# A change to a kernel

A Trainium2 kernel in raw Bass. Each change is traced through the code before it is run; then its result is given, and at the end why.

## The inputs

From the reference program:

~~~python
D_MODEL = 1024
BATCH = 1
SEQ = 1024
DEPTH = 1
DEC_BATCH = 8
DEC_SEQ = 4
PAST_LEN = 512
PAGE_SIZE = 128
ATT_HEADS = 4
QK_DIM = D_MODEL // (4 * ATT_HEADS)
QK2 = 2 * QK_DIM
V_DIM = 2 * QK_DIM
Q_W = ATT_HEADS * QK2
ATT_W = ATT_HEADS * V_DIM
POOL_WINDOWS = (2, 4, 8, 16)
POOL_GROUPS = len(POOL_WINDOWS)
POOL_GW = D_MODEL // (2 * POOL_GROUPS)
POOL_W = POOL_GROUPS * POOL_GW
POOL_PAD = max(POOL_WINDOWS) - 1
MIX_W = ATT_W + POOL_W
IN_W = 2 * Q_W + ATT_W + POOL_W
REL_BUCKETS = 32
REL_MAX_DIST = 128
Q_BLOCK = 128
PEER_HEADS = 8
PEER_KEYS = 128
PEER_EXPERTS = PEER_KEYS * PEER_KEYS
PEER_QDIM = 256
PEER_HALF = PEER_QDIM // 2
PEER_TOPK = 16
PEER_BLOCK = 128
PLE_DIM = 256
NEG_INF = -1e30
EPS = 1e-6
kernel_name = 'hymba_diffattn_pool_peer_decode_step'
~~~

The reference program's inputs, by name, type and shape:

~~~text
x_prompt: float32 [1, 1024, 1024]
x_sample: float32 [8, 4, 1024]
cache_k: float32 [1, 40, 128, 4, 128]
cache_v: float32 [1, 40, 128, 4, 128]
page_table: int32 [8, 4]
state_pool: float32 [1, 8, 15, 512]
p_prompt: float32 [1, 1, 1024, 256]
p_sample: float32 [1, 8, 4, 256]
norm_attn_g: float32 [1, 1024]
w_in: float32 [1, 1024, 2048]
lambda_q1: float32 [1, 64]
lambda_k1: float32 [1, 64]
lambda_q2: float32 [1, 64]
lambda_k2: float32 [1, 64]
subln_g: float32 [1, 128]
rel_bias: float32 [32, 4]
pool_w: float32 [1, 4, 128, 128]
pool_scale: float32 [1, 512]
w_out: float32 [1, 1024, 1024]
norm_ffn_g: float32 [1, 1024]
peer_wq: float32 [1, 1024, 2048]
peer_keys: float32 [1, 8, 2, 128, 128]
peer_u: float32 [1, 16384, 1024]
peer_v: float32 [1, 16384, 1024]
norm_pl_g: float32 [1, 1024]
w_pl: float32 [1, 256, 1024]
w_pl_gate: float32 [1, 1024, 1024]
final_norm_g: float32 [1024]
~~~

## The kernel

This version passes the check below. Parts that the changes do not touch are left out, as marked.

~~~python
from contextlib import ExitStack
import numpy as np
import concourse.bass as bass
from concourse import mybir
D = 1024
T = 128
SEQ = 1024
NT = SEQ // T
DB, DS = 8, 4
NS = DB * DS
PAST, PAGE = 512, 128
NPG = PAST // PAGE
H = 4
QK = 64
HV = 128
W4 = 512
# ... lines 17 to 22 stand in the diff
EPS = 1e-6
NEG = -1e30
LAM_INIT = 0.2
SCALE = QK ** -0.5
FMAX = -3.0e38
# ... lines 28 to 33 stand in the diff
PT_P = 9
# ... lines 35 to 41 stand in the diff
    ds = bass.ds
    x1_d = nc.dram_tensor("x1_scratch", ((NT + 1) * T, D), f32, kind="Internal").ap()
    strip_h = nc.dram_tensor("strip_scratch", (H * T * STRIP,), f32, kind="Internal")
    strip_d = strip_h.ap()
    def strip_view(offset, dims):
        return bass.AP(tensor=strip_d.tensor, offset=offset, ap=dims)
    with ExitStack() as whole:
        def sb(name, shape, dt=f32, stack=whole):
            return stack.enter_context(nc.sbuf_tensor(name, shape, dt))
        def sem(name):
            return whole.enter_context(nc.semaphore(name))
        big = sb("big", [T, KD, 2048])
        mid = sb("mid", [T, KD, D])
        ring = sb("ring", [T, RING, 2 * D])
        ident = sb("ident", [T, T])
# ... lines 57 to 88 left out
        with ExitStack() as first:
            def fb(name, shape, dt=f32):
                return sb(name, shape, dt, first)
            xt = fb("xt", [T, 2, D])
# ... lines 93 to 100 left out
            avs = fb("avs", [T, W4])
# ... lines 102 to 120 left out
        with ExitStack() as second:
            def gb(name, shape, dt=f32):
                return sb(name, shape, dt, second)
            xn_next = gb("xn_next", [T, D])
            xn_cur = gb("xn_cur", [T, D])
# ... lines 126 to 131 left out
            diag = gb("diag", [T, RING, T])
            x2T = gb("x2T", [T, KD, T])
# ... lines 134 to 137 left out
            idx = gb("idx", [T, 2, TOPK], i32)
            gate = gb("gate", [T, 2, TOPK])
            ex = gb("ex", [T, 2, TOPK])
            hdot = gb("hdot", [T, 2, TOPK])
            hgelu = gb("hgelu", [T, 2, TOPK])
            sc_sb = gb("sc_sb", [T, 256])
            sc_lo = sg[:, 0:256]
            cand = sg[:, 256:512]
            cand_lo = sc_sb
            top1 = gb("top1", [T, 2, TOPK])
            ind1 = gb("ind1", [T, 2, TOPK], u32)
            ind1f = gb("ind1f", [T, 2, TOPK])
            top2 = gb("top2", [T, TOPK])
            ind2 = gb("ind2", [T, TOPK], u32)
# ... lines 152 to 157 stand in the diff
        NS3, RT3, R3 = 6, 7, 8
        NTOP, ESUM, EREC = 10, 12, 14
        sc = whole.enter_context(nc.psum_tensor("sc", [T, 4, 512], f32))
# ... lines 161 to 169 left out
        bias_in = sem("bias_in")
        gain_ready = sem("gain_ready")
# ... lines 172 to 181 stand in the diff
        pb_ready = [sem(f"proj_ready{i}") for i in range(2)]
        pb_free = [sem(f"proj_free{i}") for i in range(2)]
# ... lines 184 to 192 left out
        o_root = sem("o_root")
        o_norm = sem("o_norm")
# ... lines 195 to 201 stand in the diff
        page_idx = sem("page_idx")
        page_in = [sem(f"page_in{i}") for i in range(RING)]
# ... lines 204 to 220 left out
        g_in = sem("g_in")
# ... lines 222 to 234 left out
        idx_ready = sem("idx_ready")
        gathered = [sem(f"gathered{i}") for i in range(RING)]
        slot_free = sem("slot_free")
        dots_done = sem("dots_done")
        gelu_done = sem("gelu_done")
        diag_ready = sem("diag_ready")
# ... lines 241 to 249 left out
        sig_ready = sem("sig_ready")
        sig_read = sem("sig_read")
# ... lines 252 to 256 left out
        def hold(eng, s, value):
            eng.wait_ge(s, value)
            eng.sem_inc(turns, 1)
# ... lines 260 to 281 left out
        SI = NT // 2
# ... lines 283 to 288 left out
        def _(sp):
# ... lines 290 to 297 left out
            ):
                sp.dma_start(dst, src).then_inc(const_in, 16)
            sp.dma_start(mid[0:BUCKETS + 1, 0:2, 0:768],
                         c_onehot.rearrange("p (a b) -> p a b", b=768)).then_inc(onehot_in, 16)
            sp.dma_start(xt[:, 0, :], x[0:T, :]).then_inc(x_in[0], 16)
            for c in range(4):
# ... lines 304 to 306 left out
                if c == 0:
                    sp.dma_start(xt[:, 1, :], x[T:2 * T, :]).then_inc(x_in[1], 16)
# ... lines 309 to 322 left out
            with sp.Fori(1, NT // 2) as i:
                for par in range(2):
# ... lines 325 to 328 left out
                    sp.wait_ge(x1_out[par], i * 16)
# ... lines 330 to 333 left out
            sp.dma_start(bandc, c_bands[SEQ - T:SEQ, :].rearrange("p (g t) -> p g t", g=H)
                         ).then_inc(band_in, 16)
            sp.wait_ge(x1_out[0], 16 * SI)
            sp.dma_start(xt[0:NS, 0, :], xs).then_inc(x_in[0], 16)
            sp.wait_ge(av_done, H * NT + H)
            sp.dma_start(st_sb[0:DB * PAD, :], state).then_inc(st_in, 16)
            near0 = SPAN + T - 1 - T
            with nc.allow_non_contiguous_dma(reason="small bias tables"):
                for h in range(H):
                    sp.dma_start(b_raw[:, h * DS:(h + 1) * DS],
                                 strip_view(h * T * STRIP + near0, [[1, T], [STRIP - 1, DS]]),
                                 allow_slow_non_contiguous=True).then_inc(bT_in, 16)
                    for b in range(DB):
# ... lines 347 to 361 stand in the diff
                if hp >= 2:
                    sp.wait_ge(wk_ready[1], hp - 1)
                sp.dma_start(wq_st[:, hp % 2, :], wq_t[hp * T:(hp + 1) * T, :]).then_inc(wq_in[hp % 2], 16)
            sp.dma_start(xn_next[:, :], x1_d[0:T, :]).then_inc(xn_in, 16)
# ... lines 366 to 371 stand in the diff
            for c in range(2):
                sp.dma_start(mid[:, :, c * W4:(c + 1) * W4],
                             w_gate[:, c * W4:(c + 1) * W4].rearrange("(k p) n -> p k n", p=T)
                             ).then_inc(gate_w_in, 16)
            sp.dma_start(p_sb[:, :, :], p_t[:, 0:T].rearrange("(k p) n -> p k n", p=T)).then_inc(p_in, 16)
            with sp.Fori(0, NT) as t:
                sp.wait_ge(xn_moved, t + 1)
                sp.dma_start(xn_next[:, :], x1_d[ds(t * T + T, T), :]).then_inc(xn_in, 16)
# ... lines 380 to 384 left out
                sp.dma_start(x2[:, :], x1_d[ds(t * T + T, T), :]).then_inc(x1_in, 16)
            sp.wait_ge(y_ready, NT + 1)
            sp.dma_start(y_s, x2[0:NS, :]).then_inc(y_out, 16)
# ... lines 388 to 398 stand in the diff
                    b, m = proj(i, par, K_)
                    hold(pool, pb_free[b], m + 2)
                    pool.dma_start(nk_p[rows, :], k_sb).then_inc(k_out, 16)
                    b, m = proj(i, par, V_)
                    hold(pool, pb_free[b], m + 2)
                    pool.dma_start(nv_p[rows, :], vals[:, ds(i * 2 + par, 1), :].rearrange(
                        "p a b -> p (a b)")).then_inc(v_out, 16)
                    for c in range(2):
                        b, m = proj(i, par, WO + c)
                        hold(pool, pb_free[b], m + 2)
                    pool.dma_start(x1_d[rows, :], xt[:, par, :]).then_inc(x1_out[par], 16)
            pool.dma_start(npool_p, u_sb[T - PAD:T, 1, :]).then_inc(new_rows_out, 16)
            b, m = proj(SI, 0, K_)
            pool.wait_ge(pb_free[b], m + 2)
            pool.dma_start(nk_s, k_sb[0:NS, :]).then_inc(k_out, 16)
# ... lines 414 to 416 left out
            b, m = proj(SI, 0, U_)
            pool.wait_ge(pb_free[b], m + 2)
            pool.dma_start(npool_s[:, PAD - DS:PAD, :], u_sb[0:NS, 0, :]).then_inc(new_rows_out, 16)
            pool.wait_ge(page_idx, 1)
            pool.wait_ge(av_done, H * NT + H)
            for n in range(2 * DB * NPG):
                if n >= RING:
                    pool.wait_ge(page_read, n - RING + 1)
                src = cache_k if n < DB * NPG else cache_v
                m = n % (DB * NPG)
                pool.indirect_dma_start(pages[:, n % RING, :], None, src,
                                        bass.IndirectOffsetOnAxis(ap=pidx[:, m:m + 1], axis=0)
                                        ).then_inc(page_in[n % RING], 16)
# ... lines 430 to 449 stand in the diff
                pe.sem_inc(pb_free[b], 1)
                pe.sem_inc(tb_free[b], 1)
# ... lines 452 to 454 left out
            for h in range(H):
                if h >= 1:
                    pe.wait_ge(strip_sb, h)
                oh = mid[0:BUCKETS + 1, 0:2, 0:768]
                for c in range(4):
                    mm = pe.matmul(sc[:, c, 0:384], AT[0:BUCKETS + 1, h, :], oh[:, c // 2, (c % 2) * 384:(c % 2) * 384 + 384],
# ... lines 461 to 570 left out
            pe.wait_ge(x_in[0], 16 * (SI + 1))
# ... lines 572 to 604 left out
            def page_turn(n):
                pe.wait_ge(page_in[n % RING], 16 * (n // RING + 1))
# ... lines 607 to 645 left out
            for bi in range(DB):
                for pg in range(NPG):
                    n = DB * NPG + bi * NPG + pg
                    pe.wait_ge(page_in[n % RING], 16 * (n // RING + 1))
# ... lines 650 to 688 left out
            pe.sem_inc(slot_free, RING)
            pe.sem_inc(route_read, 1)
            def turn_xn(t):
                pe.wait_ge(xn_ready, t + 1)
                for c in range(2):
                    for k in range(4):
                        mm = pe.transpose(tb[c][:, k * T:(k + 1) * T],
                                          xn_next[:, (4 * c + k) * T:(4 * c + k + 1) * T], ident[:, :])
                    mm.then_inc(xn_turned, 1)
                pe.wait_ge(xnT_ready, t * 2 + 2)
            def route(n, h):
                pe.wait_ge(route_read, n + 1)
                for k in range(KD):
# ... lines 702 to 724 stand in the diff
                        pe.wait_ge(x2T_ready, t * 2 + 2)
                    for k in range(2):
# ... lines 727 to 767 stand in the diff
            act.wait_ge(lam_sum, 2)
            act.activation(st[:, LAME:LAME + 2], st[:, LAMS:LAMS + 2], ACT.Exp).then_inc(lam_exp, 1)
            for h in range(H):
# ... lines 771 to 773 left out
                act.activation(S[:, h % 2, :, :].rearrange("p a b -> p (a b)")[:, 0:STRIP].rearrange(
                    "p (a b) -> p a b", b=384), sc[:, :, 0:384], ACT.Copy).then_inc(strip_sb, 1)
            def tile(R, i, par):
# ... lines 777 to 791 left out
                act.wait_ge(k_out, t * 16 + 16)
# ... lines 793 to 831 left out
                act.activation(avs[:, :], pb[b][:, :], ACT.Copy).then_inc(pb_free[b], 1)
# ... lines 833 to 840 stand in the diff
                        tile(R, i, par)
# ... lines 842 to 844 left out
            for o, dst in ((Q_, q_sb), (K_, k_sb), (V_, q_sb), (U_, u_sb[:, 0, :])):
                b, m = proj(SI, 0, o)
                act.wait_ge(pb_ready[b], m + 1)
                if o == K_:
                    act.wait_ge(k_out, 16 * NT + 16)
# ... lines 850 to 852 left out
                act.activation(dst[0:NS, :], pb[b][0:NS, :], ACT.Copy, scale=st[0:NS, XR:XR + 1]
# ... lines 854 to 888 left out
            b, m = proj(SI, 0, AV)
            act.activation(avs[0:NS, :], pb[b][0:NS, :], ACT.Copy).then_inc(pb_free[b], 1)
            act.wait_ge(o_sq, NT + 1)
            act.activation(st[0:NS, ORT:ORT + H], st[0:NS, OSS:OSS + H], ACT.Sqrt).then_inc(o_root, 1)
            for hp in range(2 * PH):
                act.wait_ge(wk_ready[0], hp + 1)
                act.activation(big[:, 0:4, hp * NK:(hp + 1) * NK],
                               pb[0][:, :].rearrange("p (a b) -> p a b", a=4), ACT.Copy
                               ).then_inc(wk_kept[0], 1)
# ... lines 898 to 903 stand in the diff
                                   ACT.Copy).then_inc(xnT_ready, 1)
            def gates(n, par):
# ... lines 906 to 932 stand in the diff
                    act.activation(sg[:, :], sc[:, 2 + c, :], ACT.Sigmoid, scale=gst[:, R2:R2 + 1]
# ... lines 934 to 958 stand in the diff
            for a in range(2):
# ... lines 960 to 967 left out
            dve.drain()
# ... lines 969 to 980 left out
            dve.drain()
# ... lines 982 to 986 left out
            dve.drain()
# ... lines 988 to 990 left out
            def mean_eps(cols, width):
                dve.drain()
                return dve.tensor_scalar(cols, cols, 1.0 / width, EPS, ALU.mult, ALU.add)
            def x_stats(i, par, P=T):
# ... lines 995 to 997 left out
                mean_eps(st[0:P, XSS + par:XSS + par + 1], D).then_inc(x_sq, 1)
            def x_turned(turn, P=T):
                for c in range(2):
                    b, m = turn(c)
                    dve.wait_ge(tb_ready[b], m + 1)
                    dve.tensor_tensor(xT[:, 4 * c:4 * c + 4, 0:P],
                                      tb[b][:, 0:4 * P].rearrange("p (a b) -> p a b", a=4),
                                      g_attn[:, 4 * c:4 * c + 4].unsqueeze(2).to_broadcast([T, 4, P]),
                                      ALU.mult).then_inc(tb_free[b], 1)
# ... lines 1007 to 1016 left out
            def normed_heads(i, par, t, P=T):
# ... lines 1018 to 1020 left out
                dve.drain()
# ... lines 1022 to 1026 left out
                dve.drain()
                av = avs[0:P, :].rearrange("p (h d) -> p h d", h=H)
                dve.tensor_tensor(av, av, st[0:P, OREC:OREC + H].unsqueeze(2).to_broadcast([P, H, HV]),
                                  ALU.mult).then_inc(o_norm, 1)
            def finish(i, par, turn, P=T):
                b, m = turn
                dve.wait_ge(tb_ready[b], m + 1)
                dve.tensor_scalar(xT[:, 0:H, 0:P], tb[b][:, 0:H * P].rearrange("p (a b) -> p a b", a=H),
                                  g_sub[:, 0:1], None, ALU.mult).then_inc(tb_free[b], 1)
# ... lines 1036 to 1041 left out
            def tile(R, i, par):
# ... lines 1043 to 1047 left out
                def scores(h):
                    if h >= 2:
                        hold(dve, av_done, t * H + h - 1 + H)
                    for a in range(2):
                        hold(dve, s_ready[a], t * H + h + 1)
                        dve.scalar_tensor_tensor(
# ... lines 1054 to 1056 left out
                            op0=ALU.mult, op1=ALU.add).then_inc(s_read[a], 1)
                    dve.drain()
# ... lines 1059 to 1062 left out
                def combine(h):
# ... lines 1064 to 1068 left out
                    dve.drain()
                    dve.tensor_tensor(st[:, c + 1:c + 2], st[:, c + 1:c + 2], st[:, NLAM:NLAM + 1], ALU.mult)
                    dve.tensor_scalar(S[:, q, 0, 0:W], S[:, q, 0, 0:W], st[:, c:c + 1], None, ALU.mult)
                    dve.drain()
                    dve.scalar_tensor_tensor(out=S[:, q, 0, 0:W], in0=S[:, q, 1, 0:W],
                                             scalar=st[:, c + 1:c + 2], in1=S[:, q, 0, 0:W],
                                             op0=ALU.mult, op1=ALU.add).then_inc(a_ready, 1)
# ... lines 1076 to 1093 left out
            dve.wait_ge(bT_in, 16 * H * (DB + 1))
# ... lines 1095 to 1097 left out
            dve.drain()
# ... lines 1099 to 1111 left out
            dve.drain()
# ... lines 1113 to 1123 left out
            dve.drain()
# ... lines 1125 to 1130 left out
            dve.drain()
            dve.tensor_tensor(st[:, SCO:SCO + 1], st[:, SCO:SCO + 1], half[:, 0:1], ALU.add)
            dve.drain()
            dve.tensor_scalar(st[:, SREC:SREC + 2], st[:, SREC:SREC + 2], st[:, SCO:SCO + 1], None, ALU.mult)
            dve.drain()
            dve.tensor_tensor(s_row, s_row, st[:, SREC:SREC + 2].unsqueeze(2).to_broadcast([T, 2, 544]),
                              ALU.mult).then_inc(sp_ready, 1)
            dve.wait_ge(page_read, 2 * DB * NPG)
            dve.tensor_copy(o_ps, sc[:, 3, 0:256])
            dve.drain()
            ov = o_ps.rearrange("p (b h a i) -> p b h a i", b=DB, h=H, a=2)
            dve.tensor_tensor(o_T.rearrange("p (h b i) -> p b h i", h=H, b=DB), ov[:, :, :, 0, :],
                              ov[:, :, :, 1, :], ALU.add).then_inc(o_sum, 1)
            normed_heads(SI, 0, NT, NS)
            finish(SI, 0, s_turn(S_O), NS)
            for hp in range(2 * PH):
                dve.wait_ge(wk_ready[1], hp + 1)
                dve.tensor_copy(big[:, 4:8, hp * NK:(hp + 1) * NK],
                                pb[1][:, :].rearrange("p (a b) -> p a b", a=4)).then_inc(wk_kept[1], 1)
            def norm_next(t):
                dve.wait_ge(xn_in, t * 16 + 16)
                dve.tensor_tensor_reduce(junk, xn_next[:, :], xn_next[:, :], 1.0, 0.0, ALU.mult,
                                         ALU.add, gst[:, NS1:NS1 + 1])
                mean_eps(gst[:, NS1:NS1 + 1], D).then_inc(xn_sq, 1)
                dve.wait_ge(xn_root, t + 1)
                dve.reciprocal(gst[:, R1:R1 + 1], gst[:, RT1:RT1 + 1])
# ... lines 1157 to 1163 stand in the diff
                seg = [slice(s * NK, (s + 1) * NK) for s in range(2)]
                for s in range(2):
                    dve.max(top1[:, s, 0:8], sc_sb[:, seg[s]])
                dve.drain()
# ... lines 1168 to 1170 left out
                dve.drain()
                for s in range(2):
                    dve.max(top1[:, s, 8:16], sc_lo[:, seg[s]])
                dve.drain()
                pairs = lambda ap: ap.rearrange("p (i j) -> p i j", i=TOPK)
# ... lines 1176 to 1181 left out
                dve.drain()
                dve.max(top2[:, 0:8], cand[:, :])
                dve.drain()
                dve.match_replace(cand_lo[:, :], top2[:, 0:8], cand[:, :], FMAX)
                dve.max_index(ind2[:, 0:8], top2[:, 0:8], cand[:, :])
                dve.drain()
# ... lines 1188 to 1191 left out
                dve.drain()
                dve.max_index(ind2[:, 8:16], top2[:, 8:16], cand_lo[:, :])
                dve.drain()
                dve.tensor_scalar(ab[:, 0, :], ind2[:, :], 4, None, ALU.logical_shift_right)
                dve.tensor_scalar(ab[:, 1, :], ind2[:, :], 15, None, ALU.bitwise_and)
                dve.drain()
                dve.tensor_copy(abf[:, :, :], ab[:, :, :])
                dve.drain()
                tmp = (cand, cand_lo)
# ... lines 1201 to 1203 left out
                dve.drain()
                for s in range(2):
                    dve.tensor_tensor(pairs(tmp[s][:, :]), pairs(tmp[s][:, :]), over_i(ind1f[:, s, :]),
                                      ALU.mult)
                dve.drain()
# ... lines 1209 to 1253 stand in the diff
                for c in range(2):
                    dve.wait_ge(x2_turned, t * 2 + c + 1)
                    dve.tensor_tensor(x2T[:, 4 * c:4 * c + 4, :],
                                      tb[c][:, :].rearrange("p (a b) -> p a b", a=4),
                                      g_pl[:, 4 * c:4 * c + 4].unsqueeze(2).to_broadcast([T, 4, T]),
                                      ALU.mult).then_inc(x2T_ready, 1)
                dve.tensor_tensor_reduce(junk, x2[:, :], x2[:, :], 1.0, 0.0, ALU.mult, ALU.add,
                                         gst[:, NS2:NS2 + 1])
                mean_eps(gst[:, NS2:NS2 + 1], D).then_inc(x2_sq, 1)
                dve.wait_ge(x2_root, t + 1)
                dve.reciprocal(gst[:, R2:R2 + 1], gst[:, RT2:RT2 + 1]).then_inc(r2_ready, 1)
            def open_tile():
                dve.tensor_copy(xn_cur[:, :], xn_next[:, :]).then_inc(xn_moved, 1)
                dve.drain()
            def gate_and_embed(t):
                for c in range(2):
                    half_c = slice(c * W4, (c + 1) * W4)
                    hold(dve, sig_ready, t * 2 + c + 1)
                    dve.wait_ge(ple_ready, t * 2 + c + 1)
                    dve.tensor_tensor(sg[:, :], sg[:, :], (pb[1], tb[1])[c][:, :], ALU.mult
                                      ).then_inc(ple_read, 1)
                    dve.drain()
                    dve.tensor_tensor(x2[:, half_c], x2[:, half_c], sg[:, :], ALU.add).then_inc(sig_read, 1)
                dve.drain()
                dve.tensor_tensor_reduce(junk, x2[:, :], x2[:, :], 1.0, 0.0, ALU.mult, ALU.add,
                                         gst[:, NS3:NS3 + 1])
                mean_eps(gst[:, NS3:NS3 + 1], D).then_inc(y_sq, 1)
                dve.wait_ge(y_root, t + 1)
                dve.reciprocal(gst[:, R3:R3 + 1], gst[:, RT3:RT3 + 1])
# ... lines 1283 to 1312 stand in the diff
    exact = BUCKETS // 2
    pos = np.maximum(n, 1).astype(np.float32) / np.float32(exact)
    large = exact + (np.log(pos) / np.float32(np.log(MAX_DIST / exact)) * np.float32(BUCKETS - exact)
                     ).astype(np.int32)
    bucket = np.where(n < exact, n, np.minimum(large, BUCKETS - 1))
    bucket = np.where(n < 0, BUCKETS, bucket)
    return (np.arange(BUCKETS + 1)[:, None] == bucket[None, :]).astype(np.float32)
def bands():
    cur = np.zeros((NT, T, H, T), np.float32)
    prev = np.zeros((T, H, T), np.float32)
    s, t = np.arange(T)[:, None], np.arange(T)[None, :]
    for g, w in enumerate(WINDOWS):
# ... lines 1325 to 1346 left out
def kernel(**inputs):
# ... lines 1348 to 1352 left out
    rows = np.arange(T)
    mask = np.where(np.arange(NS)[:, None] // DS == np.arange(DB)[None, :], 0.0, NEG).astype(np.float32)
    first_half = (rows // (H * DS)) % 2 == 0
    laid = [
# ... lines 1357 to 1359 left out
        ("p_t", np.concatenate([a["p_prompt"].reshape(SEQ, PLE), a["p_sample"].reshape(NS, PLE),
                                np.zeros((T - NS, PLE), np.float32)]).T),
        ("norm_attn_g", a["norm_attn_g"].reshape(KD, T).T), ("w_in", a["w_in"][0]),
        ("lams", np.concatenate([a["lambda_q1"], a["lambda_k1"], a["lambda_q2"], a["lambda_k2"]])),
        ("subln_g", a["subln_g"].reshape(HV, 1)), ("rel_bias", a["rel_bias"]),
        ("pool_w", a["pool_w"][0].transpose(1, 0, 2)), ("pool_scale", a["pool_scale"].reshape(H, T).T),
        ("w_out", a["w_out"][0]), ("norm_ffn_g", a["norm_ffn_g"].reshape(D)),
        ("wq_t", a["peer_wq"][0].T), ("keys_t", a["peer_keys"].reshape(2 * PH, NK, NK).transpose(0, 2, 1)),
        ("uv", np.concatenate([a["peer_u"][0], a["peer_v"][0]], axis=1)),
        ("norm_pl_g", a["norm_pl_g"].reshape(KD, T).T), ("w_pl", a["w_pl"][0]),
        ("w_gate", a["w_pl_gate"][0]), ("final_g", a["final_norm_g"]),
        ("c_ident", np.eye(T, dtype=np.float32)), ("c_onehot", onehot_buckets()),
# ... lines 1372 to 1377 stand in the diff
    for name, v in laid:
        v = np.ascontiguousarray(v)
        arrays[f"in_{name}"] = v
        args.append(nc.dram_tensor(f"in_{name}", v.shape, mybir.dt.from_np(v.dtype), kind="ExternalInput").ap())
    outs = [nc.dram_tensor(f"out_{i}", s, mybir.dt.float32, kind="ExternalOutput").ap()
            for i, s in enumerate(_OUTS)]
    front_and_experts(nc, *args, outs)
    r = run_bass_kernel_spmd(nc, [arrays], core_ids=[0])
    return tuple(r.results[0][f"out_{i}"].reshape(s) for i, s in enumerate(_SHAPES))
~~~

## The check

Each version is built for the chip and then run in the instruction-level simulator with its race detector on. The run must end, and the outputs must be finite and agree with the reference within bounds. A version can fail by a data race, a semaphore race, a deadlock, NaN or inf, wrong values, a read of memory that it has not written, or a refusal by the build. The simulator fills memory that was never written with NaN and refuses most reads of bytes that still belong to an earlier tile.

## Change 1, to the kernel above

~~~diff
--- before.py
+++ after.py
@@ -17,6 +17,7 @@
 WINDOWS = (2, 4, 8, 16)
 PAD = 15
 KD = D // 128
+GATE_AT = 6
 BUCKETS, MAX_DIST = 32, 128
 PH, NK, TOPK = 8, 128, 16
 PLE = 256
@@ -28,6 +29,9 @@
 RING = 8
 B = 2
 NB = TOPK // B
+COPIES = T // NS
+QS = TOPK // COPIES
+N0 = NT * PH
 SPAN = (NT - 1) * T
 BW = 1408
 STRIP = 1536
@@ -35,7 +39,8 @@
 def front_and_experts(nc, x, xs, cache_k, cache_v, page_table, state, p_t, norm_attn_g, w_in,
                       lams, subln_g, rel_bias, pool_w, pool_scale, w_out, norm_ffn_g, wq_t,
                       keys_t, uv, norm_pl_g, w_pl, w_gate, final_g, c_ident, c_onehot, c_bands,
-                      c_band_prev, c_band_s, c_band_sp, c_mask_s, c_half, c_row, c_iota, outs):
+                      c_band_prev, c_band_s, c_band_sp, c_mask_s, c_half, c_row, c_iota,
+                      c_fold, c_copy, outs):
     (y_p, y_s, nk_p, nv_p, npool_p, nk_s, nv_s, npool_s) = outs
     f32, i32, u32, bf16 = mybir.dt.float32, mybir.dt.int32, mybir.dt.uint32, mybir.dt.bfloat16
     ALU, ACT, AX = mybir.AluOpType, mybir.ActivationFunctionType, mybir.AxisListType
@@ -152,6 +157,8 @@
             ab = gb("ab", [T, 2, TOPK], u32)
             abf = gb("abf", [T, 2, TOPK])
             pick = gb("pick", [T, 2, TOPK])
+            fold = gb("fold", [T, T])
+            copy = gb("copy", [T, COPIES])
             gst = gb("gst", [T, 16])
         NS1, RT1, R1 = 0, 1, 2
         NS2, RT2, R2 = 3, 4, 5
@@ -172,10 +179,8 @@
         lam_sum = sem("lam_sum")
         lam_exp = sem("lam_exp")
         zeroed = sem("zeroed")
-        pad_zero = sem("pad_zero")
         x_in = [sem(f"x_in{i}") for i in range(2)]
         band_in = sem("band_in")
-        pad_out = sem("pad_out")
         x_sq = sem("x_sq")
         x_root = sem("x_root")
         x_norm = sem("x_norm")
@@ -195,7 +200,6 @@
         k_out = sem("k_out")
         v_out = sem("v_out")
         new_rows_out = sem("new_rows_out")
-        old_rows_out = sem("old_rows_out")
         x1_out = [sem(f"x1_out{i}") for i in range(2)]
         turns = sem("turns")
         st_in = sem("st_in")
@@ -347,15 +351,11 @@
                         sp.dma_start(bx_raw[b * DS:(b + 1) * DS, h * DS:(h + 1) * DS],
                                      strip_view(h * T * STRIP + SPAN + T - 1, [[1, DS], [STRIP - 1, DS]]),
                                      allow_slow_non_contiguous=True).then_inc(bT_in, 16)
-            sp.dma_start(npool_s[:, 0:PAD - DS, :], state.rearrange("(b r) n -> b r n", b=DB)[:, DS:PAD, :]
-                         ).then_inc(old_rows_out, 16)
-            sp.wait_ge(x1_out[0], 16 * (SI + 1))
+            sp.wait_ge(x1_out[0], 16 * (SI + COPIES))
             sp.wait_ge(x1_out[1], 16 * SI)
             sp.wait_ge(k_out, 16 * (NT + 2))
             sp.wait_ge(v_out, 16 * (NT + 1))
             sp.wait_ge(new_rows_out, 16 * 2)
-            sp.wait_ge(old_rows_out, 16)
-            sp.wait_ge(pad_out, 16)
             for hp in range(2 * PH):
                 if hp == 0:
                     sp.dma_start(keys_sb, keys_t.rearrange("h d k -> d h k")).then_inc(keys_in, 16)
@@ -366,6 +366,7 @@
             for dst, src in ((g_ffn[:, :], norm_ffn_g.partition_broadcast(T)),
                              (g_fin[:, :], final_g.partition_broadcast(T)),
                              (g_pl[:, :], norm_pl_g), (iota[:, :], c_iota.partition_broadcast(T)),
+                             (fold[:, :], c_fold), (copy[:, :], c_copy),
                              (wpl[:, :, :], w_pl.rearrange("(k p) n -> p k n", p=T))):
                 sp.dma_start(dst, src).then_inc(g_in, 16)
             sp.dma_start(x2[:, :], x1_d[0:T, :]).then_inc(x1_in, 16)
@@ -388,11 +389,8 @@
             sp.wait_ge(y_out, 16 * (NT + 1))
         @block.gpsimd
         def _(pool):
-            pool.memset(avs[0:T - NS, :], 0.0).then_inc(pad_zero, 1)
-            pool.wait_ge(pad_zero, 1)
-            for c in range(2):
-                pool.dma_start(x1_d[SEQ + NS:SEQ + T, c * W4:(c + 1) * W4], avs[0:T - NS, :]
-                               ).then_inc(k_out if c == 0 else pad_out, 16)
+            pool.dma_start(npool_s[:, 0:PAD - DS, :], state.rearrange("(b r) n -> b r n", b=DB)[:, DS:PAD, :]
+                           ).then_inc(k_out, 16)
             with pool.Fori(0, NT // 2) as i:
                 for par in range(2):
                     rows = ds(i * (2 * T) + par * T, T)
@@ -430,20 +428,23 @@
             for c in range(2):
                 b, m = proj(SI, 0, WO + c)
                 pool.wait_ge(pb_free[b], m + 2)
-            pool.dma_start(x1_d[SEQ:SEQ + NS, :], xt[0:NS, 0, :]).then_inc(x1_out[0], 16)
-            def gather(n, par, P):
+            for q in range(COPIES):
+                pool.dma_start(x1_d[SEQ + q * NS:SEQ + (q + 1) * NS, :], xt[0:NS, 0, :]
+                               ).then_inc(x1_out[0], 16)
+            def gather(n, first, slots):
                 hold(pool, idx_ready, n + 1)
-                for j in range(TOPK):
-                    hold(pool, slot_free, n * TOPK + j + 1)
-                    pool.indirect_dma_start(ring[0:P, j % RING, :], None, uv,
-                                            bass.IndirectOffsetOnAxis(ap=idx[0:P, par, j:j + 1], axis=0)
-                                            ).then_inc(gathered[j % RING], 16)
-            with pool.Fori(0, NT * PH // 2) as s:
-                gather(s * 2, 0, T)
-                gather(s * 2 + 1, 1, T)
-            with pool.Fori(NT * PH // 2, (NT + 1) * PH // 2) as s:
-                gather(s * 2, 0, NS)
-                gather(s * 2 + 1, 1, NS)
+                for j, (r, par) in enumerate(slots):
+                    hold(pool, slot_free, first + j + 1)
+                    pool.indirect_dma_start(ring[:, r, :], None, uv,
+                                            bass.IndirectOffsetOnAxis(ap=idx[:, par, j:j + 1], axis=0)
+                                            ).then_inc(gathered[r], 16)
+            with pool.Fori(0, N0 // 2) as s:
+                for par in range(2):
+                    gather(s * 2 + par, (s * 2 + par) * TOPK, [(j % RING, par) for j in range(TOPK)])
+            with pool.Fori(0, PH // 2) as s:
+                for par in range(2):
+                    gather(s * 2 + par + N0, (s * 2 + par) * QS + N0 * TOPK,
+                           [(par * QS + j, par) for j in range(QS)])
         @block.tensor
         def _(pe):
             for b in range(2):
@@ -702,23 +703,26 @@
                     mm = pe.matmul(pb[0][:, 0:256], xnT[:, k, :], big[:, k, ds(h * 256, 256)],
                                    start=(k == 0), stop=(k == KD - 1))
                 mm.then_inc(route_ready, 1)
-            def add_values(n, P, first, last):
+            def add_value(r, opens, closes):
+                for c in range(2):
+                    mm = pe.matmul(sc[:, c, :], diag[:, r, :], ring[:, r, D + c * 512:D + (c + 1) * 512],
+                                   start=opens, stop=closes)
+                mm.then_inc(slot_free, 1)
+            def add_values(n, first=False, last=False, between={}):
                 for k in range(NB):
                     pe.wait_ge(diag_ready, n * NB + k + 1)
                     for j in range(k * B, (k + 1) * B):
-                        end = last and j == TOPK - 1
-                        for c in range(2):
-                            mm = pe.matmul(sc[:, c, :], diag[0:P, j % RING, :],
-                                           ring[0:P, j % RING, D + c * 512:D + (c + 1) * 512],
-                                           start=first and j == 0, stop=end)
-                        mm.then_inc(slot_free, 1)
-            def gate(t):
+                        add_value(j % RING, first and j == 0, last and j == TOPK - 1)
+                    if k in between:
+                        between[k]()
+            def turn_x2(t):
                 for c in range(2):
                     pe.wait_ge(x2_ready, t * 2 + c + 1)
                     for k in range(4):
                         mm = pe.transpose(tb[c][:, k * T:(k + 1) * T],
                                           x2[:, (4 * c + k) * T:(4 * c + k + 1) * T], ident[:, :])
                     mm.then_inc(x2_turned, 1)
+            def embed(t):
                 pe.wait_ge(p_in, t * 16 + 16)
                 for c in range(2):
                     if c == 1:
@@ -727,41 +731,66 @@
                         mm = pe.matmul((pb[1], tb[1])[c][:, :], p_sb[:, k, :],
                                        wpl[:, k, c * W4:(c + 1) * W4], start=(k == 0), stop=(k == 1))
                     mm.then_inc(ple_ready, 1)
-                for c in range(2):
-                    for k in range(KD):
-                        mm = pe.matmul(sc[:, 2 + c, :], x2T[:, k, :], mid[:, k, c * W4:(c + 1) * W4],
-                                       start=(k == 0), stop=(k == KD - 1))
+            def gate_part(c, k0):
+                for k in range(k0, k0 + KD // 2):
+                    mm = pe.matmul(sc[:, 2 + c, :], x2T[:, k, :], mid[:, k, c * W4:(c + 1) * W4],
+                                   start=(k == 0), stop=(k == KD - 1))
+                if k0:
                     mm.then_inc(gate_ready, 1)
-            def step(t, h, P, more=True):
-                if h == PH - 1 and more:
-                    turn_xn(t + 1)
-                if h < PH - 1 or more:
-                    route(t * PH + h + 1, (h + 1) % PH)
-                add_values(t * PH + h, P, h == 0, h == PH - 1)
-            def later_heads(t, P, more):
+            def gate(t):
+                embed(t)
+                for c in range(2):
+                    for k0 in (0, KD // 2):
+                        gate_part(c, k0)
+            def first_heads(t):
+                turn_x2(t - 1)
+                route(t * PH + 1, 1)
+                add_values(t * PH, first=True, between={
+                    0: lambda: embed(t - 1), 1: lambda: gate_part(0, 0), 2: lambda: gate_part(0, KD // 2),
+                    3: lambda: gate_part(1, 0), 5: lambda: gate_part(1, KD // 2)})
+                route(t * PH + 2, 2)
+                add_values(t * PH + 1)
+            def later_heads(t):
                 with pe.Fori(1, PH // 2 - 1) as hh:
                     for par in range(2):
                         route(t * PH + hh * 2 + par + 1, hh * 2 + par + 1)
-                        add_values(t * PH + hh * 2 + par, P, False, False)
-                step(t, PH - 2, P)
-                step(t, PH - 1, P, more)
-            def turn_of_tile(t, P_next):
-                later_heads(t, T, True)
-                gate(t)
-                for h in range(2):
-                    step(t + 1, h, P_next)
+                        add_values(t * PH + hh * 2 + par)
+                route(t * PH + PH - 1, PH - 1)
+                add_values(t * PH + PH - 2)
+                turn_xn(t + 1)
+                route(t * PH + PH, 0)
+                add_values(t * PH + PH - 1, last=True)
             pe.wait_ge(wk_kept[0], 2 * PH)
             pe.wait_ge(wk_kept[1], 2 * PH)
             turn_xn(0)
             route(0, 0)
-            for h in range(2):
-                step(0, h, T)
+            route(1, 1)
+            add_values(0, first=True)
+            route(2, 2)
+            add_values(1)
             pe.wait_ge(gate_w_in, 32)
-            pe.wait_ge(g_in, 16 * 5)
+            pe.wait_ge(g_in, 16 * 7)
             with pe.Fori(0, NT - 1) as t:
-                turn_of_tile(t, T)
-            turn_of_tile(NT - 1, NS)
-            later_heads(NT, NS, False)
+                later_heads(t)
+                first_heads(t + 1)
+            later_heads(NT - 1)
+            route(N0 + 1, 1)
+            turn_x2(NT - 1)
+            gate(NT - 1)
+            def sample_step(s, par, opens=False, more=True, last=False):
+                if more:
+                    route(s * 2 + par + (N0 + 2), s * 2 + par + 2)
+                pe.wait_ge(diag_ready, s * 2 + par + (N0 * NB + 1))
+                for j in range(QS):
+                    add_value(par * QS + j, opens and j == 0, last and j == QS - 1)
+            for par in range(2):
+                sample_step(0, par, opens=(par == 0))
+            with pe.Fori(1, PH // 2 - 1) as s:
+                for par in range(2):
+                    sample_step(s, par)
+            for par in range(2):
+                sample_step(PH // 2 - 1, par, more=False, last=(par == 1))
+            turn_x2(NT)
             gate(NT)
         @block.scalar
         def _(act):
@@ -833,8 +862,6 @@
                 act.wait_ge(o_sq, t + 1)
                 act.activation(st[:, ORT:ORT + H], st[:, OSS:OSS + H], ACT.Sqrt).then_inc(o_root, 1)
             act.wait_ge(zeroed, 1)
-            act.wait_ge(pad_out, 16)
-            act.wait_ge(k_out, 16)
             for R in REGIONS:
                 with act.Fori(R.first, R.last) as i:
                     for par in range(2):
@@ -898,6 +925,7 @@
             def norm_next(t):
                 act.wait_ge(xn_sq, t + 1)
                 act.activation(gst[:, RT1:RT1 + 1], gst[:, NS1:NS1 + 1], ACT.Sqrt).then_inc(xn_root, 1)
+            def keep_turned(t):
                 for c in range(2):
                     act.wait_ge(xn_turned, t * 2 + c + 1)
                     act.activation(xnT[:, 4 * c:4 * c + 4, :], tb[c][:, :].rearrange("p (a b) -> p a b", a=4),
@@ -906,27 +934,22 @@
                 act.wait_ge(top_ready, n + 1)
                 act.activation(ex[:, par, :], top2[:, :], ACT.Exp, bias=gst[:, NTOP + par:NTOP + par + 1],
                                accum_out=gst[:, ESUM + par:ESUM + par + 1]).then_inc(top_exp, 1)
-            def gelu(n, par, P, k):
+            def gelu(n, par, k):
                 act.wait_ge(dots_done, n * NB + k + 1)
-                act.activation(hgelu[0:P, par, k * B:(k + 1) * B], hdot[0:P, par, k * B:(k + 1) * B],
+                act.activation(hgelu[:, par, k * B:(k + 1) * B], hdot[:, par, k * B:(k + 1) * B],
                                ACT.Gelu).then_inc(gelu_done, 1)
-            def step(n, par, P, more=True, tile_next=None, tile_last=None):
-                gelu(n, par, P, 0)
-                if tile_next is not None:
-                    norm_next(tile_next)
-                if more:
-                    gates(n + 1, 1 - par)
-                for k in range(1, NB):
-                    gelu(n, par, P, k)
-                    if k == 5 and tile_last is not None:
-                        gate(tile_last, n)
+            def step(n, par, after={}):
+                for k in range(NB):
+                    gelu(n, par, k)
+                    if k in after:
+                        after[k]()
             def close_sum(t):
                 act.wait_ge(x2_sq, t + 1)
                 act.activation(gst[:, RT2:RT2 + 1], gst[:, NS2:NS2 + 1], ACT.Sqrt).then_inc(x2_root, 1)
-            def gate(t, n=None):
+            def gate(t, chosen=None):
                 act.wait_ge(r2_ready, t + 1)
-                if n is not None:
-                    act.wait_ge(idx_ready, n + 2)
+                if chosen is not None:
+                    act.wait_ge(idx_ready, chosen)
                 for c in range(2):
                     hold(act, gate_ready, t * 2 + c + 1)
                     act.wait_ge(sig_read, t * 2 + c + 1)
@@ -934,25 +957,42 @@
                                    ).then_inc(sig_ready, 1)
                 act.wait_ge(y_sq, t + 1)
                 act.activation(gst[:, RT3:RT3 + 1], gst[:, NS3:NS3 + 1], ACT.Sqrt).then_inc(y_root, 1)
-            def later_heads(t, P, more):
+            def first_heads(t):
+                n = t * PH
+                step(n, 0, {0: lambda: (close_sum(t - 1), gates(n + 1, 1)),
+                            GATE_AT: lambda: gate(t - 1, n + 2)})
+                step(n + 1, 1, {0: lambda: gates(n + 2, 0)})
+            def later_heads(t):
                 with act.Fori(1, PH // 2 - 1) as hh:
                     for par in range(2):
-                        step(t * PH + hh * 2 + par, par, P)
-                step(t * PH + PH - 2, 0, P)
-                step(t * PH + PH - 1, 1, P, more, t + 1 if more else None)
-                close_sum(t)
-            def turn_of_tile(t, P_next):
-                later_heads(t, T, True)
-                step((t + 1) * PH, 0, P_next, tile_last=t)
-                step((t + 1) * PH + 1, 1, P_next)
+                        n = t * PH + hh * 2 + par
+                        step(n, par, {0: lambda: gates(n + 1, 1 - par)})
+                n = t * PH + PH - 2
+                step(n, 0, {0: lambda: gates(n + 1, 1), 2: lambda: norm_next(t + 1)})
+                step(n + 1, 1, {0: lambda: keep_turned(t + 1), 2: lambda: gates(n + 2, 0)})
             norm_next(0)
+            keep_turned(0)
             gates(0, 0)
-            for h in range(2):
-                step(h, h, T)
+            step(0, 0, {0: lambda: gates(1, 1)})
+            step(1, 1, {0: lambda: gates(2, 0)})
             with act.Fori(0, NT - 1) as t:
-                turn_of_tile(t, T)
-            turn_of_tile(NT - 1, NS)
-            later_heads(NT, NS, False)
+                later_heads(t)
+                first_heads(t + 1)
+            later_heads(NT - 1)
+            close_sum(NT - 1)
+            gates(N0 + 1, 1)
+            gate(NT - 1, N0 + 2)
+            def sample_step(s, par, more=True):
+                act.wait_ge(dots_done, s * 2 + par + (N0 * NB + 1))
+                act.activation(hgelu[:, par, 0:QS], hdot[:, par, 0:QS], ACT.Gelu).then_inc(gelu_done, 1)
+                if more:
+                    gates(s * 2 + par + (N0 + 2), par)
+            with act.Fori(0, PH // 2 - 1) as s:
+                for par in range(2):
+                    sample_step(s, par)
+            for par in range(2):
+                sample_step(PH // 2 - 1, par, more=False)
+            close_sum(NT)
             gate(NT)
         @block.vector
         def _(dve):
@@ -1157,7 +1197,16 @@
                 dve.drain()
                 dve.scalar_tensor_tensor(out=xn_next[:, :], in0=xn_next[:, :], scalar=gst[:, R1:R1 + 1],
                                          in1=g_ffn[:, :], op0=ALU.mult, op1=ALU.mult).then_inc(xn_ready, 1)
-            def choose(n, par):
+            def own_quarter(dst, src):
+                own = cand_lo[:, TOPK:2 * TOPK].rearrange("p (j q) -> p j q", q=COPIES)
+                dve.tensor_tensor(own,
+                                  src.rearrange("p (j q) -> p j q", q=COPIES),
+                                  copy[:, :].unsqueeze(1).to_broadcast([T, QS, COPIES]), ALU.mult)
+                dve.drain()
+                dve.tensor_reduce(pick[:, 0, 0:QS], own, AX.X, ALU.add)
+                dve.drain()
+                return dve.tensor_copy(dst, pick[:, 0, 0:QS])
+            def choose(n, par, copies=False):
                 dve.wait_ge(route_ready, n + 1)
                 dve.tensor_copy(sc_sb[:, :], pb[0][:, 0:256]).then_inc(route_read, 1)
                 dve.drain()
@@ -1209,45 +1258,51 @@
                 for s in range(2):
                     dve.tensor_reduce(pick[:, s, :], pairs(tmp[s][:, :]), AX.X, ALU.add)
                 dve.drain()
-                dve.scalar_tensor_tensor(out=idx[:, par, :], in0=pick[:, 0, :], scalar=float(NK),
-                                         in1=pick[:, 1, :], op0=ALU.mult, op1=ALU.add).then_inc(idx_ready, 1)
+                if copies:
+                    dve.scalar_tensor_tensor(out=cand_lo[:, 0:TOPK], in0=pick[:, 0, :], scalar=float(NK),
+                                             in1=pick[:, 1, :], op0=ALU.mult, op1=ALU.add)
+                    dve.drain()
+                    own_quarter(idx[:, par, 0:QS], cand_lo[:, 0:TOPK]).then_inc(idx_ready, 1)
+                else:
+                    dve.scalar_tensor_tensor(out=idx[:, par, :], in0=pick[:, 0, :], scalar=float(NK),
+                                             in1=pick[:, 1, :], op0=ALU.mult, op1=ALU.add
+                                             ).then_inc(idx_ready, 1)
             def gates(n, par):
                 dve.wait_ge(top_exp, n + 2)
                 dve.reciprocal(gst[:, EREC + par:EREC + par + 1], gst[:, ESUM + par:ESUM + par + 1])
                 dve.drain()
                 dve.tensor_scalar(gate[:, par, :], ex[:, par, :], gst[:, EREC + par:EREC + par + 1], None,
                                   ALU.mult)
-            def dots(n, par, P, k):
+            def sample_gates(n, par):
+                gates(n, par)
+                dve.drain()
+                own_quarter(gate[:, par, 0:QS], gate[:, par, :])
+            def dot(r, par, j, use):
+                dve.wait_ge(gathered[r], use)
+                return dve.tensor_tensor_reduce(ring[:, r, 0:D], ring[:, r, 0:D], xn_cur[:, :],
+                                                1.0, 0.0, ALU.mult, ALU.add, hdot[:, par, j:j + 1])
+            def dots(n, par, k):
                 for j in range(k * B, (k + 1) * B):
-                    r = j % RING
-                    dve.wait_ge(gathered[r], n * 32 + (j // RING) * 16 + 16)
-                    ins = dve.tensor_tensor_reduce(ring[0:P, r, 0:D], ring[0:P, r, 0:D], xn_cur[0:P, :],
-                                                   1.0, 0.0, ALU.mult, ALU.add, hdot[0:P, par, j:j + 1])
+                    ins = dot(j % RING, par, j, n * 32 + (j // RING) * 16 + 16)
                 ins.then_inc(dots_done, 1)
-            def coefficients(n, par, P, k):
+            def coefficients(n, par, k):
                 dve.wait_ge(gelu_done, n * NB + k + 1)
                 hold(dve, slot_free, n * TOPK + (k + 1) * B)
                 for j in range(k * B, (k + 1) * B):
-                    ins = dve.tensor_scalar(diag[0:P, j % RING, :], ident[0:P, :],
-                                            hgelu[0:P, par, j:j + 1], gate[0:P, par, j:j + 1],
-                                            ALU.mult, ALU.mult)
+                    ins = dve.tensor_scalar(diag[:, j % RING, :], ident[:, :], hgelu[:, par, j:j + 1],
+                                            gate[:, par, j:j + 1], ALU.mult, ALU.mult)
                 ins.then_inc(diag_ready, 1)
-            def step(n, par, P, more=True, tile_next=None, tile_last=None):
+            def step(n, par, after={}, dotted={}):
                 for k in range(NB):
-                    dots(n, par, P, k)
-                    coefficients(n, par, P, k)
-                    if k == 0:
-                        if tile_next is not None:
-                            norm_next(tile_next)
-                        if more:
-                            choose(n + 1, 1 - par)
-                    if k == 4 and more:
-                        gates(n + 1, 1 - par)
-                    if k == 5 and tile_last is not None:
-                        gate_and_embed(tile_last)
-            def close_sum(t):
+                    dots(n, par, k)
+                    if k in dotted:
+                        dotted[k]()
+                    coefficients(n, par, k)
+                    if k in after:
+                        after[k]()
+            def close_sum(t, slots=PH * TOPK):
                 dve.wait_ge(x1_in, t * 16 + 16)
-                hold(dve, slot_free, t * (PH * TOPK) + PH * TOPK + RING)
+                hold(dve, slot_free, t * (PH * TOPK) + slots + RING)
                 for c in range(2):
                     half_c = slice(c * W4, (c + 1) * W4)
                     dve.tensor_tensor(x2[:, half_c], x2[:, half_c], sc[:, c, :], ALU.add).then_inc(x2_ready, 1)
@@ -1283,30 +1338,60 @@
                 dve.drain()
                 dve.scalar_tensor_tensor(out=x2[:, :], in0=x2[:, :], scalar=gst[:, R3:R3 + 1],
                                          in1=g_fin[:, :], op0=ALU.mult, op1=ALU.mult).then_inc(y_ready, 1)
-            def later_heads(t, P, more):
+            def first_heads(t):
+                n = t * PH
+                open_tile()
+                step(n, 0, {0: lambda: choose(n + 1, 1), 4: lambda: gates(n + 1, 1),
+                            GATE_AT: lambda: gate_and_embed(t - 1)},
+                     {0: lambda: close_sum(t - 1)})
+                step(n + 1, 1, {0: lambda: choose(n + 2, 0), 4: lambda: gates(n + 2, 0)})
+            def later_heads(t, copies=False):
                 with dve.Fori(1, PH // 2 - 1) as hh:
                     for par in range(2):
-                        step(t * PH + hh * 2 + par, par, P)
-                step(t * PH + PH - 2, 0, P)
-                step(t * PH + PH - 1, 1, P, more, t + 1 if more else None)
-                close_sum(t)
-            def turn_of_tile(t, P_next):
-                later_heads(t, T, True)
-                open_tile()
-                step((t + 1) * PH, 0, P_next, tile_last=t)
-                step((t + 1) * PH + 1, 1, P_next)
-            dve.wait_ge(g_in, 16 * 5)
+                        n = t * PH + hh * 2 + par
+                        step(n, par, {0: lambda: choose(n + 1, 1 - par), 4: lambda: gates(n + 1, 1 - par)})
+                n = t * PH + PH - 2
+                step(n, 0, {0: lambda: choose(n + 1, 1), 2: lambda: norm_next(t + 1),
+                            4: lambda: gates(n + 1, 1)})
+                step(n + 1, 1, {2: lambda: choose(n + 2, 0, copies),
+                                5: lambda: (sample_gates if copies else gates)(n + 2, 0)})
+            dve.wait_ge(g_in, 16 * 7)
             norm_next(0)
             choose(0, 0)
             gates(0, 0)
             dve.drain()
             open_tile()
-            for h in range(2):
-                step(h, h, T)
+            step(0, 0, {0: lambda: choose(1, 1), 4: lambda: gates(1, 1)})
+            step(1, 1, {0: lambda: choose(2, 0), 4: lambda: gates(2, 0)})
             with dve.Fori(0, NT - 1) as t:
-                turn_of_tile(t, T)
-            turn_of_tile(NT - 1, NS)
-            later_heads(NT, NS, False)
+                later_heads(t)
+                first_heads(t + 1)
+            later_heads(NT - 1, copies=True)
+            open_tile()
+            close_sum(NT - 1)
+            choose(N0 + 1, 1, True)
+            sample_gates(N0 + 1, 1)
+            gate_and_embed(NT - 1)
+            def sample_step(s, par, more=True):
+                for j in range(QS):
+                    ins = dot(par * QS + j, par, j, s * 16 + (N0 * 32 + 16))
+                ins.then_inc(dots_done, 1)
+                if more:
+                    choose(s * 2 + par + (N0 + 2), par, True)
+                dve.wait_ge(gelu_done, s * 2 + par + (N0 * NB + 1))
+                hold(dve, slot_free, (s * 2 + par) * QS + (N0 * TOPK + QS))
+                for j in range(QS):
+                    ins = dve.tensor_scalar(diag[:, par * QS + j, :], fold[:, :], hgelu[:, par, j:j + 1],
+                                            gate[:, par, j:j + 1], ALU.mult, ALU.mult)
+                ins.then_inc(diag_ready, 1)
+                if more:
+                    sample_gates(s * 2 + par + (N0 + 2), par)
+            with dve.Fori(0, PH // 2 - 1) as s:
+                for par in range(2):
+                    sample_step(s, par)
+            for par in range(2):
+                sample_step(PH // 2 - 1, par, more=False)
+            close_sum(NT, PH * QS)
             gate_and_embed(NT)
 def onehot_buckets():
     n = SPAN + T - 1 - np.arange(STRIP)
@@ -1372,6 +1457,8 @@
         ("c_bands", cur), ("c_band_prev", prev), ("c_band_s", s_cur), ("c_band_sp", s_old),
         ("c_mask_s", mask), ("c_half", np.stack([first_half, ~first_half], 1).astype(np.float32)),
         ("c_row", rows.astype(np.float32)[:, None]), ("c_iota", np.arange(TOPK, dtype=np.float32)),
+        ("c_fold", (rows[:, None] % NS == rows[None, :] % NS).astype(np.float32)),
+        ("c_copy", (rows[:, None] // NS == np.arange(COPIES)[None, :]).astype(np.float32)),
     ]
     nc = bacc.Bacc("TRN2", target_bir_lowering=False, num_devices=1)
     arrays, args = {}, []
~~~

### Trace

1. Hunks, in order.
- Constants: `GATE_AT=6`, `COPIES=128//32=4`, `QS=16//4=4`, `N0=8*8=64`.
- Signature and `laid`: `c_fold` [128,128] and `c_copy` [128,4] are added. SBUF gains `fold` (512 B) and `copy` (16 B) per partition.
- Semaphores `pad_zero`, `pad_out` and `old_rows_out` go. The state-to-`npool_s` copy moves to Pool and increments `k_out`.
- SP: `x1_out[0]` wait becomes `16*(SI+COPIES)`, and `g_in` receives seven loads.
- Pool: four copies of the sample rows go to `x1_d`; `gather` is rewritten.
- PE, ACT and DVE: `close_sum`, `turn_x2`, `embed` and PE's gate move into the next tile's head 0. `norm_next` moves to head 6, and the sample tile uses `QS` slots per head.

2. Removed pad path. Does anything still need a wait on it? The memset of `avs`, its two DMAs and both ACT waits are gone together. Rows SEQ+32..SEQ+127 are now written by copies q=1..3, and q=0 writes the first 32, so all 128 rows are written before SP reads them.

3. `k_out` counts. State copy 1, tiles 8, sample 1 gives 10, and SP waits `16*(NT+2)`=160. ACT tile 0 waits 16. Can tile 0's own K store supply that? Pool issues it only after `pb_free` from ACT's K copy, which follows the wait, so only the state copy can. Tile 1 waits 32, with exactly two increments issued by then. Sample waits 144: state plus eight. Every wait equals the full sum issued so far, so a slow state copy cannot be masked. The copy's destination rows 0..10 are disjoint from rows 11..14.

4. `x1_out[0]`: four tile stores plus four copies is 128, and SP waits 16*8=128, the full sum. It also covers the last reads of `xt`, whose bytes the second group may reuse. The loads of `fold` and `copy` come after that wait. DVE waits `g_in` 112 and PE waits 112, for 7 loads.

5. Space. Growth is 528 B. The allocations are partly left out, so no total can be formed.

6. Route sequence on PE: 0,1,2 in the prologue. `later_heads(0)` has hh=1,2 routing 3..6 and adding 2..5, then route 7, add 6, turn, route 8, add 7. `first_heads(1)` routes 9, adds 8, routes 10, adds 9. After tile 7 the last is 64; the tail routes 65; the sample steps route 66..71, with head `s*2+par+2` at most 7, so columns end at 2048. All 72 occur once.

7. Deadlock around the moved `norm_next`? DVE does it after coefficients 2 of head 6, and ACT does its Sqrt after gelu 2, which precedes it. PE `turn_xn` follows `add_values` of head 6. ACT `keep_turned` sits after gelu 0 of head 7 and needs only head 6's diags. DVE coefficients up to k=2 in head 7 need `slot_free` n*16+6, meaning no slot of head 7 consumed. `choose(n+2,0)` at k=2 then gets its route. It closes.
`xnT` is rewritten only after `xn_turned`, which follows route 7's reads.

8. Can SP overwrite `xn_next` while PE transposes it? SP waits `xn_moved`; `open_tile` follows `choose(n+2,0)`, which waited for the route issued after `turn_xn`.

9. `first_heads`. DVE: `open_tile`, dots 0, `close_sum(t-1)`, coefficients 0. ACT: gelu 0, `close_sum`, gates. PE: `turn_x2`, route n+1, then the diag wait. `close_sum` needs `slot_free` t*128+8, reached by the end of `later_heads`. PE first writes `sc` banks 0 and 1 with `start=True` after `diag_ready`, which follows DVE's reads of them. No collision there.

10. The gate's groups in `sc` banks 2 and 3 interleave with adds in banks 0 and 1. The Trainium skill's PSUM page confines a first-matmul clear to one bank, so the open sums keep their bits. `gate_part(1,4)` follows k=5, and DVE and ACT use the gate after k=6, so it is already due. `tb[1]` for `embed` follows the visible `x2T_ready` wait, and the next `turn_xn` waits `xn_ready`, issued after `gate_and_embed`.

11. `sg` is shared: `sc_lo`, `cand` and the sigmoid output. ACT waits `idx_ready` n+2, so `choose(n+1)` is finished, and `choose(n+2)` follows `gate_and_embed` on DVE. In the tail ACT waits N0+2=66, met by `choose(65)`. `sample_gates` scratch lies in `sc_sb`, not `sg`. `gate(NT)` waits `r2_ready` 9, after all choices.

12. `own_quarter`: source columns 0..15 and product 16..31 of `cand_lo`, disjoint. Product, drain, reduce to `pick`, drain, copy. Partition q*32+s keeps ranks 4j+q, for both idx and gate. Values reach 16383, exact in fp32, and are cast to int32 by the final copy. `diag[p,m]` = fold*gelu*gate, so the product sums four copies for each residue mod 32: 16 ranks once each. Rows 0..31 are right and the others repeat them, apart from the zero-padded embedding.

13. Sample counts. `gathered[r]` before is 64*32=2048; s=0 wants 2064, s=3 wants 2112. Pool's r=`par*4+j` matches item (2s+par)*4+j mod 8. `slot_free`: first sample gather wants 1025; final close wants 1024+32+8=1064, which is 8+1024+32 increments. `diag_ready`, `dots_done` and `gelu_done` start at 513 and end at 520, one per head on each side.

14. Is `idx[par]` rewritten under a running gather? `choose(N0+2s+par+2)` comes after all four dots of the same parity waited for their gathers. `choose(65,1)` follows all dots of head 63. `choose(64,0)` follows head 62's. It is safe.

15. Is `gate[:,1,0:4]` read too soon? It is copied at the end of (s=2, par=1) without a drain. Step (3,0) then runs dots with `dots_done`, and DVE waits for the `gelu_done` that ACT raises from it; (3,1) does so again. Those completions are later DVE instructions on a FIFO engine, so the copy has finished.

16. SP's hidden waits on `p_sb` and `x2`: lines left out. The visible order has `y_ready` for tile t-1 in `first_heads(t)`, before `norm_next(t+1)` and `close_sum(t)` need the next loads. `junk` is also left out, so its bytes are not judged.

17. `n` inside the lambdas: each is called during `step`, before `n` changes. The register expressions match forms already in the code.

18. Weighing. No printed line gives a fault. The riskiest new access is the rewrite of `idx[:, par, 0:QS]` beside Pool's gathers, closed by `dve.wait_ge(gathered[r], use)` in `dot`. Remaining risk lies in the unseen lines and in space. The forecast is a pass.

Verdict before the run: it passes the check (chance of passing: 82 in 100).

### Result

The version passed the check.

## Why change 1 passed

A near version failed with a data race:

~~~text
RaceCondition: Single-core race (core 0)
WRITE(sg) without proper synchronization with prior op WRITE(sg) which is Activation instruction #895, but this WRITE is only synchronized with Activation instructions through #894.
Prior Instruction I-5371 : ACT Activation wait:S[sig_read]>=15 out=[dt.float32@sg_set:[[512, 128], [1, 512]]] in=[dt.float32@sc_set+1024:[[2048, 128], [1, 512]], 0, dt.float32@gst_set+5:[[16, 128], [1, 1]], 0] func=ActivationFunctionType.Sigmoid  update:S[sig_ready]++1
[cut]
~~~

From that version to this one:

~~~diff
--- before.py
+++ after.py
@@ -1199,10 +1199,10 @@
                                          in1=g_ffn[:, :], op0=ALU.mult, op1=ALU.mult).then_inc(xn_ready, 1)
             def own_quarter(dst, src):
-                dve.tensor_tensor(cand[:, 0:TOPK].rearrange("p (j q) -> p j q", q=COPIES),
+                own = cand_lo[:, TOPK:2 * TOPK].rearrange("p (j q) -> p j q", q=COPIES)
+                dve.tensor_tensor(own,
                                   src.rearrange("p (j q) -> p j q", q=COPIES),
                                   copy[:, :].unsqueeze(1).to_broadcast([T, QS, COPIES]), ALU.mult)
                 dve.drain()
-                dve.tensor_reduce(pick[:, 0, 0:QS], cand[:, 0:TOPK].rearrange("p (j q) -> p j q", q=COPIES),
-                                  AX.X, ALU.add)
+                dve.tensor_reduce(pick[:, 0, 0:QS], own, AX.X, ALU.add)
                 dve.drain()
                 return dve.tensor_copy(dst, pick[:, 0, 0:QS])
~~~

The tightest place is the tail before the sample steps. ACT runs `gate(NT - 1, N0 + 2)`, whose sigmoid writes all of `sg` once `idx_ready` reaches 66. The end of `choose(N0 + 1, 1, True)` raises that count. DVE then goes straight on to `sample_gates(N0 + 1, 1)`, and nothing orders it against the sigmoid until the `sig_ready` wait in `gate_and_embed(NT - 1)`. Whatever `own_quarter` uses as scratch there must therefore lie outside `sg`. The line `own = cand_lo[:, TOPK:2 * TOPK]` ensures that, because `cand_lo = sc_sb`, a buffer that the sigmoid does not touch.

The near version put the product in `cand[:, 0:TOPK]`, and `cand = sg[:, 256:512]`, so it wrote columns 256 to 271 of `sg`. Its message names an ACT sigmoid into `sg` with `wait:S[sig_read]>=15`. From `t * 2 + c + 1`, 15 is t=7, c=0, the first half of that same tail gate. The later write is not named; it is likely the product in `sample_gates(N0 + 1, 1)`.

The deciding rule comes from the code and the message: two engines' writes to the same bytes of a buffer need a semaphore between them. The Trainium skill's architecture overview likewise calls unsynchronised access to the same memory a real hazard. The near version on a chip was not run.

The trace in hindsight. The forecast was right. Step 11 decided it: the tail sigmoid is released at 66 by `choose(65)`, and the scratch "lies in `sc_sb`, not `sg`". Step 12 is false in part: "source columns 0..15 and product 16..31 of `cand_lo`" holds for the index call only; in `sample_gates` the source is `gate[:, par, :]`, still disjoint from the product. Recounting confirms 160 and 144 on `k_out`, 128 on `x1_out[0]`, 2064 to 2112 on `gathered`, 1025 and 1064 on `slot_free`, and 513 to 520. Step 18 ranked the `idx` rewrite as riskiest, while the near version broke at the scratch that step 11 closed. Steps 5 and 16 rested on left-out lines; the result settles space, and the waits for `p_sb`, `x2` and `junk` in the simulator.

To carry over. When a new helper borrows scratch through an alias, resolve the alias to its buffer and check each call site against the other engine's writes to that buffer, above all a call placed just after the increment that releases that engine.
